# A change to a kernel

A Trainium2 kernel in raw Bass. Each change is traced through the code before it is run; then its result is given, and at the end why.

## The inputs

From the reference program:

~~~python
D_MODEL = 1024
BATCH = 1
SEQ = 512
DEPTH = 2
N_MIXERS = 2
N_MLSTM_LAYERS = (DEPTH + N_MIXERS - 1) // N_MIXERS
N_ATTN_LAYERS = DEPTH // N_MIXERS
MLSTM_HEADS = 4
MLSTM_QK_DIM = D_MODEL // (2 * MLSTM_HEADS)
MLSTM_V_DIM = D_MODEL // MLSTM_HEADS
MLSTM_CHUNK = 128
MLSTM_N_GATES = 4 * MLSTM_HEADS
MLSTM_IN_WIDTH = 2 * MLSTM_HEADS * MLSTM_QK_DIM + 2 * D_MODEL + MLSTM_N_GATES
FGATE_BIAS_LO = 3.0
FGATE_BIAS_HI = 6.0
ATTN_HEAD_DIM = 64
ATTN_Q_HEADS = D_MODEL // ATTN_HEAD_DIM
ATTN_KV_HEADS = 4
ATTN_GROUP = ATTN_Q_HEADS // ATTN_KV_HEADS
WINDOW = 128
ATTN_BLOCK = 128
ATTN_IN_WIDTH = (ATTN_Q_HEADS + 2 * ATTN_KV_HEADS) * ATTN_HEAD_DIM
ROPE_THETA = 10000.0
D_FF = -(-(8 * D_MODEL) // (3 * 256)) * 256
EPS = 1e-6
N_HEADS_A = 8
HEAD_DIM_A = 64
KV_LATENT = 256
IDX_HEADS = 8
IDX_DIM = 64
TOPK_MAX = 256
Q_BLOCK = 128
SSM_D_INNER = 1024
SSM_HEADS = 16
SSM_HEAD_DIM = SSM_D_INNER // SSM_HEADS
SSM_GROUPS = 2
SSM_STATE = 128
SSM_CONV = 4
SSM_CHUNK = 128
def setup_inputs(seed=0):
    out = dict(first_inputs(seed))
    for name, value in second_inputs(seed + 1).items():
        if name != "x":
            out[name + "_2"] = value
    return out
def setup_inputs(seed=0):
    import zlib
    import numpy as np
    out = dict(_drawn_inputs(seed))
    spreads = {}
    factors = {'attn_sink': 8.0,
     'l0_kv_norm_2': 8.0,
     'l0_ssm_norm_2': 2.859,
     'l0_ffn_norm_2': 3.407,
     'l1_conv_norm_2': 2.698,
     'l1_ffn_norm_2': 6.102,
     'final_norm_2': 2.826}
    for name, (base, spread) in spreads.items():
        noise = np.random.default_rng([zlib.crc32(name.encode()), seed]).standard_normal(out[name].shape)
        drawn = base * np.exp(spread * noise) if base else spread * noise
        out[name] = __import__('jax').numpy.asarray(drawn.astype(out[name].dtype))
    for name, factor in factors.items():
        out[name] = (out[name] * factor).astype(out[name].dtype)
    return out
~~~

## The kernel

This version passes the check below. Parts that the changes do not touch are left out, as marked.

~~~python
from contextlib import ExitStack
import numpy as np
import concourse.bass as bass
from concourse import mybir
F32 = mybir.dt.float32
F32R = mybir.dt.float32r
BF16 = mybir.dt.bfloat16
I32 = mybir.dt.int32
ALU = mybir.AluOpType
ACT = mybir.ActivationFunctionType
AX_X = mybir.AxisListType.X
ds = bass.ds
P = 128
S = 512
# ... lines 15 to 22 left out
MH, MDK, MDV = 4, 128, 256
AH, AKV, AHD, WINDOW = 16, 4, 64, 128
# ... lines 25 to 27 left out
def build(nc, A, out, stop_after=99):
    def rows(w, kt0, nk, c0, n):
        return w[kt0 * P:(kt0 + nk) * P, c0:c0 + n].rearrange("(k p) n -> p k n", p=P)
    panels, groups = [], []
    first_panel, first_group = {}, {}
# ... lines 33 to 57 left out
    panel(w, 0, engine="dve", parts=[(0, g0, MH), (32, g0 + 2 * MH, MH), (P, g0 + MH, MH), (P + 32, g0 + 3 * MH, MH)])
# ... lines 59 to 75 left out
    for j in range(4):
        parts = []
        for t in (2 * j, 2 * j + 1):
            for half in range(2):
                head = 8 * (t // 4) + 4 * half + t % 4
# ... lines 81 to 87 left out
    panel(w, 0, engine="dve", parts=[(0, o_ik, HDA), (HDA, o_ik, HDA), (P, o_iw, NHA), (P + 32, o_dt, SH)])
# ... lines 89 to 121 left out
    group_panel, n = [], 0
# ... lines 123 to 139 left out
    drained_at = [None] * len(groups)
    emptied = {"act": 0, "dve": 0, "gate": 0}
    for g, (_, e) in enumerate(groups):
        if e in emptied:
            emptied[e] += 1
            drained_at[g] = (e, emptied[e])
    for name, norm in OUT_NORM.items():
        for c in range(D // PW):
            drained_at[first_group[name] + c] = ("stream", 4 * norm + c + 1)
    for j in range(6):
        drained_at[first_group["s_xbc"] + j] = ("conv", 2 * j + 2)
    for name in FFN:
        for j in range(NPAIR):
            drained_at[first_group[name + "_up"] + 2 * j + 1] = ("unit", unit_of[name] + j + 1)
    ctx = ExitStack()
    with ctx:
        def sem(name):
            return ctx.enter_context(nc.semaphore(name))
# ... lines 158 to 161 left out
        def put(name, shape, dt=F32):
            size = int(np.prod(shape[1:])) * (2 if dt == BF16 else 4)
            t = nc.alloc_sbuf_tensor_at(name, shape, dt, offset=cursor[0])
            cursor[0] = (cursor[0] + size + 63) // 64 * 64
            assert cursor[0] <= top, (name, cursor[0] - top)
            return t
# ... lines 168 to 174 left out
        sq = put("sq", [P, 2, S])
        tmp = put("tmp", [P, 2, S])
        rstd = put("rstd", [P, S])
        ident = put("ident", [P, P])
        ones = put("ones", [P, P])
        cols = put("cols", [P, 98])
        cols2 = put("cols2", [P, 84])
# ... lines 182 to 189 left out
        wrow = put("wrow", [98, P])
        wrow2 = put("wrow2", [84, P])
# ... lines 192 to 207 left out
        w_q = put("w_q", [P, AH, S], F32R)
        w_khi = put("w_khi", [P, AKV, S], F32R)
        w_klo = put("w_klo", [P, AKV, S], F32R)
        w_v = put("w_v", [P, NT, AKV * AHD])
        w_o = put("w_o", [P, NT, AH * AHD])
        w_mask = put("w_mask", [P, 3 * P])
        w_sink = put("w_sink", [P, AH])
# ... lines 215 to 222 stand in the diff
        w_ang = put("w_ang", [P, S])
        w_int = put("w_int", [P, S], I32)
        w_perm = put("w_perm", [P, P])
# ... lines 226 to 280 left out
        bank = ctx.enter_context(nc.psum_tensor("bank", [P, 8, 512], F32))
        SUM = 7
        SCORE_BANKS = (0, 1, 6, 7)
        w_landed = [sem(f"w_landed{i}") for i in range(2)]
        hi_split = sem("hi_split")
        lo_split = sem("lo_split")
        w_used = sem("w_used")
# ... lines 288 to 293 stand in the diff
        t_ready = sem("t_ready")
        t_hi = sem("t_hi")
        t_lo = sem("t_lo")
        drained = {"act": sem("drained_act"), "dve": sem("drained_dve"), "stream": x_upd, "unit": t_ready,
# ... lines 298 to 301 left out
        dve_chain = sem("dve_chain")
# ... lines 303 to 305 left out
        par_in = sem("par_in")
# ... lines 307 to 309 left out
        cols_done = sem("cols_done")
# ... lines 311 to 341 left out
        w_rot = sem("w_rot")
        w_rope = sem("w_rope")
# ... lines 344 to 370 left out
        drained["conv"] = s_sems["conv"]
        OFF = [0, 512, 896, 1152]
# ... lines 373 to 375 left out
        def spaced(n):
            return n - sum(1 for a in AT_ONCE if a < n)
        def q_head(r, t, half):
            tile = 2 * (r - 1) + t
            return 8 * (tile // 4) + 4 * half + tile % 4
        chained = {"dve": 0, "act": 0, "pool": 0}
        chain_sem = {"dve": dve_chain, "act": act_chain, "pool": pool_chain}
        def link(eng, who, ins):
            chained[who] += 1
            ins.then_inc(chain_sem[who], 1)
            eng.wait_ge(chain_sem[who], chained[who])
        NPAR = 16 * 16
# ... lines 388 to 427 left out
        def _(pe):
            def xn(k):
                return xn_hi[:, k, :], xn_lo[:, k, :]
            def wait_pair(g):
                if g >= 2:
                    e, c = drained_at[g - 2]
                    pe.wait_ge(drained[e], c)
# ... lines 435 to 457 left out
            def project(name, count, unit=None, by_token=False):
                for i in range(count):
                    g = first_group[name] + i
                    wait_pair(g)
                    if by_token:
                        products_by_token(group_panel[g], g)
                    else:
                        products(group_panel[g], KD, 0, xn, g, unit=unit if i == 0 else None)
            def norm_sum(n):
# ... lines 467 to 479 stand in the diff
            def out_proj(name, norm, rhs, unit, kts=((0, KD),)):
                for c in range(D // PW):
                    g = first_group[name] + c
                    wait_pair(g)
                    for i, (kt0, nk) in enumerate(kts):
                        products(group_panel[g] + i, nk, kt0, rhs, g, i == 0, i == len(kts) - 1,
                                 unit=unit if c == 0 else None)
            def ffn(name):
# ... lines 488 to 492 left out
                def half(j, i, first=False):
                    if i == 0:
                        if dg or not first:
                            pe.wait_ge(drained["gate"], j + dg)
# ... lines 497 to 661 left out
            def turn_out(o, unit, count, out_sem, value):
                pe.wait_ge(out_sem, value)
                for k in range(count):
                    if k >= 2:
                        pe.wait_ge(t_lo, unit + k - 1)
                    for t in range(NT):
                        mm = pe.transpose(bank[:, k % 2, t * P:(t + 1) * P], o[:, t, k * P:(k + 1) * P], ident[:])
                    mm.then_inc(t_ready, 1)
                pe.wait_ge(t_lo, unit + count)
# ... lines 671 to 680 stand in the diff
                pe.wait_ge(w_factor, 1)
                for t in range(NT):
# ... lines 683 to 688 stand in the diff
                    wait_pair(g)
                    products(group_panel[g], KD, 0, xn, g)
                    if j >= 1:
                        rotate(j)
                rotate(4)
                g = first_group["a_out"]
                wait_pair(g)
                wait_pair(g + 1)
                pe.wait_ge(w_qklo, 6)
                attention(w_quads, w_names, w_sem, before=lambda Q: Q == 8 and pe.wait_ge(w_qklo, 10))
                turn_out(w_o, unit_of["a_h"], KD, w_sem["out"], len(w_quads))
                out_proj("a_out", 3, xn, unit_of["a_h"])
            def renorm():
                norm_sum(5)
            def sparse_and_scan():
# ... lines 704 to 707 left out
                for t in range(NT):
                    mm = pe.transpose(bank[:, 6, t * 48:(t + 1) * 48], s_row[:, 0, t * P:(t + 1) * P], ident[0:48, 0:48])
                mm.then_inc(q["iwt"], 1)
                pe.wait_ge(q["rows"], 5)
                pe.wait_ge(q["iwc"], 1)
                for t in range(NT):
                    pe.transpose(bank[:, 6, (2 * t) * 48:(2 * t + 1) * 48], s_row[:, 1, t * P:(t + 1) * P], ident[0:48, 0:48])
                    mm = pe.transpose(bank[:, 6, (2 * t + 1) * 48:(2 * t + 2) * 48], s_run[:, OFF[t]:OFF[t] + P],
                                      ident[0:48, 0:48])
# ... lines 717 to 727 left out
                pe.wait_ge(q["sq"], 1)
# ... lines 729 to 735 left out
                for i in range(8):
# ... lines 737 to 742 left out
                    mm.then_inc(q["kv"], 1)
# ... lines 744 to 780 left out
                def head(h):
# ... lines 782 to 794 left out
                for h in range(SH):
                    if h + 1 < SH:
                        spread(h + 1)
                    head(h)
# ... lines 799 to 804 left out
            def short_conv():
                for j in range(12):
                    g = first_group["c_in"] + j
                    wait_pair(g)
                    products(group_panel[g], KD, 0, xn, g, unit=unit_of["n7"] if j == 0 else None)
                    if j == 0:
# ... lines 811 to 819 stand in the diff
                    pe.wait_ge(x_upd, (k - 4) // 2 + 1)
# ... lines 821 to 826 stand in the diff
            if "f0" in todo:
                ffn("f0")
            if "a" in todo:
# ... lines 830 to 850 left out
        def _(act):
            def split_hi(n):
# ... lines 853 to 856 left out
                act.activation(w_hi[n % 2][:, 0:nk, :], w_raw[n % 2][:, 0:nk, :], ACT.Copy).then_inc(hi_split, 1)
# ... lines 858 to 860 left out
            def wait_group(g):
                act.wait_ge(w_used, group_panel[g] + groups[g][0])
            def pair(g):
                return bank[:, 2 * (g % 2):2 * (g % 2) + 2, :]
            def unit_hi(u, dst):
                act.wait_ge(t_ready, u + 1)
                act.activation(dst, tmp[:, u % 2, :], ACT.Copy).then_inc(t_hi, 1)
            def squares(r):
# ... lines 869 to 875 stand in the diff
                    act.wait_ge(sum_closed, r // 4)
                c = 2 * (r % 4)
                act.activation(sq[:], xT[:, c:c + 2, :], ACT.Square).then_inc(sq_done, 1)
            def root(n):
                act.wait_ge(sum_closed, n + 1)
                act.activation(rstd[:], bank[:, SUM, :], ACT.Sqrt, bias=eps_col[:, 0:1], scale=1.0 / D)\
# ... lines 882 to 886 left out
            def weighted_units(n, last, beside=False):
                if not beside:
                    act.wait_ge(w_used, last + 1)
                for k in range(KD):
                    unit_hi(unit_of[f"n{n}"] + k, xn_hi[:, k, :])
                    if k == 5:
                        squares(4 * n + 3)
                next_hi(last)
            def ffn(name):
# ... lines 896 to 898 left out
                def pairs(j, first=False):
                    act.wait_ge(w_landed[n % 2], j * 16 + (landed_at[n] + 16))
                    act.wait_ge(w_used, j * 2 + (n + 1))
                    act.activation(w_hi[n % 2][:], w_raw[n % 2][:], ACT.Copy).then_inc(hi_split, 1)
                    if first:
                        root(nrm)
                    act.wait_ge(drained["gate"], j + (dg + 1))
                    act.activation(sq[:], sq[:], ACT.Silu).then_inc(silu_done, 1)
                    act.wait_ge(t_ready, j + (u + 1))
                    act.activation(a_hi[:, ds(j * 2, 2), :], tmp[:], ACT.Copy).then_inc(t_hi, 1)
                    act.wait_ge(w_landed[(n + 1) % 2], j * 16 + (landed_at[n + 1] + 16))
                    act.wait_ge(w_used, j * 2 + (n + 2))
                    act.activation(w_hi[(n + 1) % 2][:], w_raw[(n + 1) % 2][:], ACT.Copy).then_inc(hi_split, 1)
# ... lines 912 to 924 left out
            def mlstm():
                norm(0)
                for j in range(2):
                    g = first_group["m_q"] + j
                    wait_group(g)
                    act.activation(m_qT[:, 2 * j:2 * j + 2, :], pair(g), ACT.Copy, scale=float(MDK) ** -0.5)\
                       .then_inc(drained["act"], 1)
# ... lines 932 to 945 left out
                for j in range(2):
                    g = first_group["m_k"] + j
                    wait_group(g)
                    act.activation(m_kT[:, 2 * j:2 * j + 2, :], pair(g), ACT.Copy).then_inc(drained["act"], 1)
# ... lines 950 to 952 left out
                for j in range(4):
                    g = first_group["m_o"] + j
                    wait_group(g)
                    act.activation(m_oT[:, 2 * j:2 * j + 2, :], pair(g), ACT.Sigmoid).then_inc(drained["act"], 1)
# ... lines 957 to 997 left out
            def attention(quads, m, q):
# ... lines 999 to 1010 left out
                def copy(e):
# ... lines 1012 to 1016 left out
                    act.activation(m["pt"][e % 2][:, 0:nb, :], bank[:, 2 + e % 2, 0:u["n"]].rearrange("p (j t) -> p j t", t=P),
                                   ACT.Copy).then_inc(q["pt_act"], 1)
# ... lines 1019 to 1028 left out
            def turn_out(unit, count, hi):
                for k in range(count):
                    act.wait_ge(t_ready, unit + k + 1)
                    act.activation(hi[:, k, :], bank[:, k % 2, :], ACT.Copy).then_inc(t_hi, 1)
            def window_attention():
                act.wait_ge(w_used, first_panel["a_k"])
                act.dma_start(w_int[:], A["positions"][0].partition_broadcast(P)).then_inc(w_par, 16)
                act.dma_start(w_freq[:], A["inv_freq"]).then_inc(w_par, 16)
# ... lines 1037 to 1057 stand in the diff
                    if r >= 1:
                        turned_hi(r - 1)
                    next_hi(group_panel[g])
                raw_pair(first_group["a_k"], 0)
                root(2)
                act.wait_ge(w_arg, 1)
                act.activation(w_cos[:], w_cos[:], ACT.Sin).then_inc(w_trig, 1)
                act.wait_ge(w_arg, 2)
                act.activation(w_sin[:], w_sin[:], ACT.Sin).then_inc(w_trig, 1)
                next_hi(first_panel["a_v"])
# ... lines 1068 to 1072 left out
                for c in range(3):
                    squares(12 + c)
# ... lines 1075 to 1080 left out
            def sparse_and_scan():
# ... lines 1082 to 1100 left out
                def queries(name, dst, done):
                    for j in range(2):
                        g = first_group[name] + j
                        wait_group(g)
                        act.activation(dst[:, 2 * j:2 * j + 2, :], pair(g), ACT.Copy).then_inc(drained["act"], 1)
                        act.wait_ge(drained["act"], drained_at[g][1])
# ... lines 1107 to 1117 left out
                act.activation(sq[:], pair(g), ACT.Square).then_inc(q["sq"], 1)
                act.activation(s_ckv[:], pair(g), ACT.Copy).then_inc(drained["act"], 1)
                next_hi(group_panel[g])
                act.wait_ge(q["sum"], 1)
                act.activation(rstd[:], bank[:, 6, :], ACT.Sqrt, bias=eps_col[:, 0:1], scale=1.0 / LAT).then_inc(q["std"], 1)
                queries("s_q", s_qT, "q")
                for i in range(8):
                    act.wait_ge(q["kv"], i + 1)
                    dst = s_kT[:, i, :] if i < 4 else s_v[:, i - 4, :]
                    act.activation(dst, bank[:, 4 + i % 2, :], ACT.Copy).then_inc(q["kvd"], 1)
                act.wait_ge(q["score"], len(INDEX))
                for j in range(6):
# ... lines 1130 to 1133 left out
                    for t in range(2):
                        k = 2 * j + t
                        act.activation(s_acc[:, t, :], pair(g)[:, t, :], ACT.Identity, scale=cols2[:, 36 + k:37 + k],
                                       bias=cols2[:, 48 + k:49 + k]).then_inc(q["tap"], 1)
# ... lines 1138 to 1142 left out
                for j in range(4):
                    g = first_group["s_z"] + j
                    wait_group(g)
                    act.activation(s_z[:, 2 * j:2 * j + 2, :], pair(g), ACT.Silu).then_inc(drained["act"], 1)
# ... lines 1147 to 1154 left out
                def decays(h):
                    if h >= 2:
                        act.wait_ge(q["y"], h - 1)
                    for i, parts in enumerate((((0, 0),), ((1, 0), (3, 384)), ((2, 0),))):
                        x = 3 * h + i
                        act.wait_ge(q["bc"], x + 1)
                        for j, o in parts:
                            n = S - j * P
                            last = act.activation(s_dec[h % 2][:, OFF[j]:OFF[j] + n], bank[:, x % 4, o:o + n], ACT.Exp,
                                                  bias=s_col[:, j, 1, 32 + h:33 + h])
                        last.then_inc(q["dec"], 1)
                def square_y(t):
# ... lines 1167 to 1169 left out
                    act.activation(sq[:, t % 2, :], s_xbc[:, t, :], ACT.Square).then_inc(q["ysq"], 1)
# ... lines 1171 to 1189 left out
            def short_conv():
                for j in range(4):
# ... lines 1192 to 1195 left out
                    act.activation(c_gate[:], pair(g), ACT.Copy).then_inc(drained["act"], 1)
# ... lines 1197 to 1203 left out
                for c in range(3):
                    squares(32 + c)
# ... lines 1206 to 1209 left out
            for src in (A["norm_mix_w"][0], A["norm_ffn_w"][0], A["norm_mix_w"][1], A["norm_ffn_w"][1],
                        A["norm_final_w"], A["l0_attn_norm_2"], A["l0_ffn_norm_2"], A["l1_conv_norm_2"],
                        A["l1_ffn_norm_2"], A["final_norm_2"], A["mlstm_norm_w"][0], A["l0_ssm_norm_2"]):
                act.dma_start(wrow[r:r + KD, :], src.rearrange("(k p) -> k p", p=P)).then_inc(par_in, 16)
                r += KD
            act.dma_start(wrow[r:r + 2, :], A["l0_kv_norm_2"].rearrange("(k p) -> k p", p=P)).then_inc(par_in, 16)
            act.dma_start(wrow2[0:48, :], A["l0_conv_w_2"].rearrange("t (k p) -> (t k) p", p=P)).then_inc(par_in, 16)
            act.dma_start(wrow2[48:60, :], A["l0_conv_b_2"].rearrange("(k p) -> k p", p=P)).then_inc(par_in, 16)
            act.dma_start(wrow2[60:84, :], A["l1_conv_w_2"].rearrange("t (k p) -> (t k) p", p=P)).then_inc(par_in, 16)
            for d in range(2):
                for which in range(2):
# ... lines 1221 to 1231 stand in the diff
            if "a" in todo:
                window_attention()
            if "f1" in todo:
# ... lines 1235 to 1247 left out
        def _(dve):
            def split_lo(n):
                dve.wait_ge(hi_split, n + 1)
                nk = panels[n][0]
                dve.tensor_tensor(w_lo[n % 2][:, 0:nk, :], w_raw[n % 2][:, 0:nk, :],
                                  w_hi[n % 2][:, 0:nk, :].bitcast(F32), ALU.subtract).then_inc(lo_split, 1)
            def next_lo(n):
                if n + 2 < NPAN:
                    split_lo(n + 2)
            def wait_group(g):
                dve.wait_ge(w_used, group_panel[g] + groups[g][0])
            def pair(g):
                return bank[:, 2 * (g % 2):2 * (g % 2) + 2, :]
            def unit_lo(u, hi, lo):
                dve.wait_ge(t_hi, u + 1)
                dve.tensor_tensor(lo, tmp[:, u % 2, :], hi.bitcast(F32), ALU.subtract).then_inc(t_lo, 1)
            def add_stream(g, c):
# ... lines 1265 to 1270 stand in the diff
                u = unit_of[f"n{n}"]
                for k in range(KD + 1):
                    if k < KD:
                        if u + k >= 2:
                            dve.wait_ge(t_lo, u + k - 1)
                        dve.scalar_tensor_tensor(out=tmp[:, (u + k) % 2, :], in0=xT[:, k, :],
                                                 scalar=cols[:, 8 * n + k:8 * n + k + 1], in1=rstd[:],
# ... lines 1278 to 1280 left out
            def weighted_units(n, g, last, beside=False):
                u = unit_of[f"n{n}"]
                def unit(k):
                    dve.wait_ge(t_lo, u + k - 1)
                    dve.tensor_scalar(tmp[:, (u + k) % 2, :], xT[:, k, :], cols[:, 8 * n + k:8 * n + k + 1], None,
# ... lines 1286 to 1296 left out
            def ffn(name):
# ... lines 1298 to 1301 left out
                def pairs(j, first=False):
# ... lines 1303 to 1309 left out
                    dve.tensor_tensor(sq[:], pair(g), factor, ALU.mult).then_inc(drained["gate"], 1)
# ... lines 1311 to 1313 left out
                    dve.tensor_tensor(tmp[:], sq[:], pair(g + 1), ALU.mult).then_inc(up_read, 1)
                    dve.wait_ge(up_read, j + (ds_ + 1))
                    dve.tensor_tensor(tmp[:], tmp[:], factor, ALU.mult).then_inc(t_ready, 1)
# ... lines 1317 to 1334 left out
            def mlstm():
# ... lines 1336 to 1338 left out
                for d in range(2):
                    r = 32 * d
                    last = dve.tensor_tensor(small[:, 40 + MH * d:40 + MH * (d + 1)], ident[:, r:r + MH],
                                             ident[:, 64 + r:64 + r + MH], ALU.add)
                    link(dve, "dve", last)
                for i in range(2 * MH):
                    dve.tensor_scalar(m_sel[:, i, :], ones[0:100, :], small[0:100, 40 + i:41 + i], -1.0,
# ... lines 1346 to 1354 left out
                for d in range(2):
                    last = dve.tensor_scalar(m_row[rr[d], 1, :], bank[rr[d], b + 1, :], m_bg[rr[d], 1:2], 0.0,
                                             ALU.add, ALU.min)
                    dve.tensor_scalar(m_row[rr[d], 2, :], bank[rr[d], b, :], m_bg[rr[d], 0:1], None, ALU.add)
                link(dve, "dve", dve.engine_nop())
                dve.engine_nop().then_inc(drained["dve"], 1)
# ... lines 1361 to 1366 stand in the diff
                for d in range(2):
                    link(dve, "dve", dve.tensor_tensor(m_row[rr[d], 2, :], m_row[rr[d], 2, :], m_row[rr[d], 1, :], ALU.subtract))
                for d in range(2):
                    link(dve, "dve", dve.tensor_tensor_scan(way(m_row[rr[d], 3, :], d), way(m_row[rr[d], 2, :], d),
                                                            way(m_row[rr[d], 2, :], d), 0.0, ALU.max, ALU.max))
                for d in range(2):
                    dve.tensor_tensor(m_row[rr[d], 1, :], m_row[rr[d], 1, :], m_row[rr[d], 3, :], ALU.add).then_inc(m_gates, 1)
                for d in range(2):
                    link(dve, "dve", dve.tensor_copy(m_max[rr[d], :], m_row[rr[d], 3, :]))
# ... lines 1376 to 1382 stand in the diff
                    g = first_group["m_v"] + j
                    wait_group(g)
                    dve.tensor_copy(m_v[:, :, j, 0:MDV], pair(g).rearrange("p b (t n) -> p (b t) n", t=2))\
                       .then_inc(drained["dve"], 1)
                    next_lo(group_panel[g])
                for j in range(4):
                    next_lo(first_panel["m_o"] + j)
# ... lines 1390 to 1406 left out
                def numerator(h, i):
# ... lines 1408 to 1422 left out
                    dve.scalar_tensor_tensor(out=hs, in0=bank[:, b + 1, 0:MDV], scalar=rec[:, 1:2], in1=hs,
                                             op0=ALU.mult, op1=ALU.add).then_inc(m_hsum, 1)
                    dve.engine_nop().then_inc(m_rel, 1)
                def mean_square(h):
                    o = 4 + 4 * (h % 2)
                    dve.wait_ge(m_ss, NT * (h + 1))
                    dve.tensor_scalar(small[:, 24 + 4 * (h % 2):28 + 4 * (h % 2)], small[:, o:o + 4], 1.0 / MDV, EPS,
                                      ALU.mult, ALU.add).then_inc(m_ms, 1)
                def scale(h):
                    dve.wait_ge(m_rs, h + 1)
                    for t in range(NT):
                        last = dve.tensor_scalar(m_hs[:, h % 2, t, :], m_hs[:, h % 2, t, :],
                                                 small[:, 32 + 4 * (h % 2) + t:33 + 4 * (h % 2) + t], None, ALU.mult)
                    last.then_inc(m_hn, 1)
# ... lines 1437 to 1529 left out
            def window_attention():
# ... lines 1531 to 1535 left out
                for b in range(4):
                    dve.memset(w_sign[b * 32:(b + 1) * 32, :], 1.0 if b % 2 else -1.0)
                    last = dve.tensor_copy(w_perm[:, b * 32:(b + 1) * 32], ident[:, (b ^ 1) * 32:((b ^ 1) + 1) * 32])
                last.then_inc(w_ready, 1)
# ... lines 1540 to 1543 left out
                for turn, shift, dst in ((0.25, np.pi / 2, w_cos), (0.0, 0.0, w_sin)):
# ... lines 1545 to 1550 left out
                    dve.tensor_scalar(dst[:], w_t2[:], -PI, None, ALU.max).then_inc(w_arg, 1)
                    if dst is w_cos:
                        dve.wait_ge(w_arg, 1)
                        next_lo(first_panel["a_k"])
                dve.wait_ge(w_arg, 2)
                dve.wait_ge(std_done, 3)
                dve.reciprocal(rstd[:], rstd[:]).then_inc(w_factor, 1)
                dve.wait_ge(w_factor, 1)
                g = first_group["a_v"]
# ... lines 1560 to 1562 left out
                dve.tensor_tensor(w_v[:], pair(g).rearrange("p b (t n) -> p (b t) n", t=2),
                                  w_rcol[:].unsqueeze(2).to_broadcast([P, NT, PW]), ALU.mult).then_inc(drained["dve"], 1)
                next_lo(first_panel["a_v"])
                dve.wait_ge(w_trig, 2)
                link(dve, "dve", dve.tensor_tensor(w_cos[:], w_cos[:], rstd[:], ALU.mult))
                link(dve, "dve", dve.scalar_tensor_tensor(out=w_sin[:], in0=w_sin[:], scalar=w_sign[:, 0:1], in1=rstd[:],
# ... lines 1569 to 1601 stand in the diff
                for c in range(3):
                    add_stream(first_group["a_out"] + c, c)
                    next_lo(first_panel["a_out"] + c)
                weighted_units(3, first_group["a_out"] + 3, first_panel["a_out"] + 3)
            def renorm():
                dve.wait_ge(std_done, 5)
                link(dve, "dve", dve.reciprocal(rstd[:], rstd[:]))
                for c in range(4):
                    for k in (2 * c, 2 * c + 1):
# ... lines 1611 to 1616 stand in the diff
                norm(5)
                g = first_group["s_misc"]
                dve.wait_ge(q["zero"], 1)
# ... lines 1620 to 1622 left out
                dve.tensor_copy(s_row[32:48, 0, :], bank[32:48, 2 * (g % 2) + 1, :]).then_inc(drained["dve"], 1)
                dve.wait_ge(drained["dve"], drained_at[g][1])
                dve.engine_nop().then_inc(q["row"], 1)
                next_lo(group_panel[g])
                next_lo(first_panel["s_iq"])
# ... lines 1628 to 1631 left out
                link(dve, "dve", dve.tensor_scalar(s_row[r, 2, :], s_row[r, 0, :], s_par[r, 0:1], 0.0, ALU.add, ALU.max))
                dve.tensor_tensor(s_row[r, 1, :], s_row[r, 1, :], s_row[r, 2, :], ALU.add).then_inc(q["rows"], 1)
                dve.wait_ge(q["rows"], 1)
                link(dve, "dve", dve.tensor_scalar(s_row[r, 2, :], s_row[r, 1, :], s_par[r, 2:3], -1.0, ALU.mult, ALU.mult))
                for j in range(NT):
                    n = S - j * P
                    dve.tensor_tensor_scan(s_run[r, OFF[j]:OFF[j] + n], ones[r, 0:1].to_broadcast([16, n]), s_row[r, 2, j * P:S],
                                           0.0, ALU.mult, ALU.add).then_inc(q["rows"], 1)
# ... lines 1640 to 1649 left out
                for i, (c, h) in enumerate(INDEX):
# ... lines 1651 to 1655 left out
                    else:
                        dve.scalar_tensor_tensor(out=x, in0=s_relu[:, i % 2, 0:n], scalar=s_iw[:, c, h:h + 1], in1=x,
                                                 op0=ALU.mult, op1=ALU.add).then_inc(q["score"], 1)
# ... lines 1659 to 1681 left out
                dve.wait_ge(drained["act"], drained_at[first_group["s_ckv"]][1])
                for t in range(2):
                    dve.scalar_tensor_tensor(out=s_ckv[:, t, :], in0=s_ckv[:, t, :], scalar=cols[:, 96 + t:97 + t],
                                             in1=rstd[:], op0=ALU.mult, op1=ALU.mult).then_inc(q["norm"], 1)
# ... lines 1686 to 1689 left out
                for j in range(6):
                    g = first_group["s_xbc"] + j
                    for tap in (2, 1, 0):
                        sh = 3 - tap
                        for t in range(2):
# ... lines 1695 to 1697 left out
                            last = dve.scalar_tensor_tensor(out=s_acc[:, t, sh:S], in0=pair(g)[:, t, 0:S - sh],
# ... lines 1699 to 1702 left out
                            else:
                                last.then_inc(q["conv"], 1)
# ... lines 1705 to 1708 left out
                dve.tensor_copy(s_identb[:], ident[:]).then_inc(q["sel"], 1)
# ... lines 1710 to 1714 left out
                dve.wait_ge(q["rows"], 5)
# ... lines 1716 to 1738 left out
                def gate(t):
                    dve.wait_ge(q["y"], 2 * t + 2)
                    dve.scalar_tensor_tensor(out=s_xbc[:, t, :], in0=s_xbc[:, t, :], scalar=s_par[:, 8 + t:9 + t],
                                             in1=bank[:, 4 + t % 2, :], op0=ALU.mult, op1=ALU.add).then_inc(q["yd"], 1)
# ... lines 1743 to 1768 left out
            def short_conv():
                for j in range(4):
# ... lines 1771 to 1777 left out
                    dve.wait_ge(drained["act"], drained_at[g][1])
                    dve.tensor_tensor(c_u[:], c_gate[:], pair(g + 1), ALU.mult).then_inc(drained["dve"], 1)
                    dve.wait_ge(drained["dve"], drained_at[g + 1][1])
# ... lines 1781 to 1784 left out
                    for tap in (2, 1, 0):
                        sh = 2 - tap
                        for t in range(2):
                            k = 2 * j + t
                            wcol = cols2[:, 60 + 8 * tap + k:61 + 8 * tap + k]
                            if tap == 2:
                                last = dve.tensor_scalar(c_acc[:, t, :], c_u[:, t, :], wcol, None, ALU.mult)
                            else:
                                last = dve.scalar_tensor_tensor(out=c_acc[:, t, sh:S], in0=c_u[:, t, 0:S - sh], scalar=wcol,
# ... lines 1794 to 1798 left out
                    for t in range(2):
                        last = dve.tensor_tensor(tmp[:, (u + t) % 2, :], c_acc[:, t, :], pair(g + 2)[:, t, :], ALU.mult)
                    last.then_inc(drained["dve"], 1)
                    dve.wait_ge(drained["dve"], drained_at[g + 2][1])
                    for t in range(2):
                        b = (u + t) % 2
                        dve.tensor_tensor(tmp[:, b, :], tmp[:, b, :], rstd[:], ALU.mult).then_inc(t_ready, 1)
                    for t in range(2):
                        unit_lo(u + t, c_hi[:, 2 * j + t, :], c_lo[:, 2 * j + t, :])
                    next_lo(group_panel[g] + 2)
                for c in range(3):
                    add_stream(first_group["c_out"] + c, c)
                    next_lo(first_panel["c_out"] + c)
                weighted_units(8, first_group["c_out"] + 3, first_panel["c_out"] + 3, beside=True)
# ... lines 1813 to 1827 stand in the diff
                ffn("f0")
            if "a" in todo:
                window_attention()
# ... lines 1831 to 1843 left out
            link(dve, "dve", dve.reciprocal(rstd[:], rstd[:]))
# ... lines 1845 to 1856 left out
        def _(pool):
            pool.memset(ones[:], 1.0).then_inc(consts, 1)
# ... lines 1859 to 1884 left out
            def add_squares(n):
                for c in range(3):
                    pool.wait_ge(sq_done, 4 * n + c + 1)
                    if c == 0:
                        pool.tensor_tensor(rstd[:], sq[:, 0, :], sq[:, 1, :], ALU.add).then_inc(sq_added, 1)
                    else:
                        pool.wait_ge(sq_added, 3 * spaced(n) + c)
                        link(pool, "pool", pool.tensor_tensor(rstd[:], rstd[:], sq[:, 0, :], ALU.add))
                        pool.tensor_tensor(rstd[:], rstd[:], sq[:, 1, :], ALU.add).then_inc(sq_added, 1)
# ... lines 1894 to 1897 left out
            if "a" in todo:
                pool.wait_ge(sum_closed, 3)
# ... lines 1900 to 1909 left out
            if "s" in todo:
                q = s_sems
                pool.wait_ge(sum_closed, 6)
# ... lines 1913 to 1940 left out
def layout(inputs):
# ... lines 1942 to 1944 left out
    half = AHD // 2
# ... lines 1946 to 1960 left out
~~~

## The check

Each version is built for the chip and then run in the instruction-level simulator with its race detector on. The run must end, and the outputs must be finite and agree with the reference within bounds. A version can fail by a data race, a semaphore race, a deadlock, NaN or inf, wrong values, a read of memory that it has not written, or a refusal by the build. The simulator fills memory that was never written with NaN and refuses most reads of bytes that still belong to an earlier tile. The race detector takes semaphore waits and drains, with what follows from them, as order. Queue order serves between TensorE's matmuls and transposes, except in the row-tile case below; on another engine it does not order a compute instruction's write after an earlier compute instruction's read, whatever the distance. It also counts as data races, when nothing orders them, two engines on one PSUM bank and 32-partition quadrant, reads included; two matmuls from different row tiles of one tiling mode into one bank and quadrant; and two Pool instructions in which different Q7 cores both read or both write the same 16 partitions, the cores being counted from each operand's start partition. A wait on an engine's compute instruction covers its earlier compute instructions. Most reads of SBUF or PSUM bytes last written under another tensor's name are refused, padding included.

## Change 1, to the kernel above

~~~diff
--- before.py
+++ after.py
@@ -215,8 +215,8 @@
         w_rcol = put("w_rcol", [P, NT])
         w_st = put("w_st", [P, 96])
         w_tail = cursor[0]
-        w_raw2 = put("w_raw2", [P, 2, S])
-        w_t1 = put("w_t1", [P, 2, S])
+        w_raw2 = put("w_raw2", [P, 4, S])
+        w_t1 = put("w_t1", [P, 4, S])
         w_t2 = put("w_t2", [P, S])
         w_cos = put("w_cos", [P, S])
         w_sin = put("w_sin", [P, S])
@@ -288,6 +288,7 @@
         x_upd = sem("x_upd")
         sq_done = sem("sq_done")
         sq_added = sem("sq_added")
+        sq_paired = sem("sq_paired")
         sq_summed = sem("sq_summed")
         sum_closed = sem("sum_closed")
         std_done = sem("std_done")
@@ -467,13 +468,13 @@
                 if n >= 1:
                     pe.wait_ge(std_done, n)
                 if n in AT_ONCE:
-                    for c in range(3):
-                        pe.wait_ge(sq_done, 4 * n + c + 1)
-                        pe.matmul(bank[:, SUM, :], ones[:], sq[:, 0, :], start=c == 0, stop=False)
-                        pe.matmul(bank[:, SUM, :], ones[:], sq[:, 1, :], start=False, stop=False).then_inc(sq_summed, 1)
-                else:
-                    pe.wait_ge(sq_added, 3 * spaced(n) + 3)
-                    pe.matmul(bank[:, SUM, :], ones[:], rstd[:], start=True, stop=False)
+                    for c in range(4):
+                        pe.wait_ge(sq_paired, 4 * (n - spaced(n)) + c + 1)
+                        pe.matmul(bank[:, SUM, :], ones[:], tmp[:, c % 2, :], start=c == 0, stop=c == 3)\
+                          .then_inc(sq_summed if c < 3 else sum_closed, 1)
+                    return
+                pe.wait_ge(sq_added, 3 * spaced(n) + 3)
+                pe.matmul(bank[:, SUM, :], ones[:], rstd[:], start=True, stop=False)
                 pe.wait_ge(sq_done, 4 * n + 4)
                 pe.matmul(bank[:, SUM, :], ones[:], sq[:, 0, :], start=False, stop=False)
                 pe.matmul(bank[:, SUM, :], ones[:], sq[:, 1, :], start=False, stop=True).then_inc(sum_closed, 1)
@@ -671,10 +672,11 @@
             def window_attention():
                 def rotate(r):
                     for t in range(2):
+                        slot = 2 * (r % 2) + t
                         pe.wait_ge(w_rawd, 2 * r + t + 1)
-                        if r >= 1:
-                            pe.wait_ge(w_rope, 2 * (r - 1) + t + 1)
-                        pe.matmul(bank[:, 4 + t, :], w_perm[:], w_raw2[:, t, :], start=True, stop=True).then_inc(w_rot, 1)
+                        if r >= 2:
+                            pe.wait_ge(w_rope, 2 * (r - 2) + t + 1)
+                        pe.matmul(bank[:, 4 + slot, :], w_perm[:], w_raw2[:, slot, :], start=True, stop=True).then_inc(w_rot, 1)
                 project("a_k", 1, unit=unit_of["n2"])
                 norm_sum(2)
                 project("a_v", 1, by_token=True)
@@ -683,6 +685,8 @@
                     mm = pe.transpose(bank[:, 6, t * P:(t + 1) * P], rstd[:, t * P:(t + 1) * P], ident[:])
                 mm.then_inc(w_fturned, 1)
                 pe.wait_ge(w_ready, 1)
+                g = first_group["a_v"]
+                pe.wait_ge(drained["dve"], drained_at[g][1])
                 rotate(0)
                 for j in range(4):
                     g = first_group["a_q"] + j
@@ -811,9 +815,6 @@
                         norm_sum(7)
                 out_proj("c_out", 8, lambda k: (c_hi[:, k, :], c_lo[:, k, :]), unit_of["c_h"])
             pe.wait_ge(consts, 5)
-            pe.wait_ge(par_in, NPAR)
-            pe.transpose(bank[:, 4, 0:98], wrow[:], ident[0:98, 0:98])
-            pe.transpose(bank[:, 5, 0:84], wrow2[:], ident[0:84, 0:84]).then_inc(started, 1)
             pe.wait_ge(x_in, 16)
             for k in range(KD):
                 if k >= 4:
@@ -821,6 +822,9 @@
                 for t in range(NT):
                     mm = pe.transpose(bank[:, k % 4, t * P:(t + 1) * P], x_tok[:, t, k * P:(k + 1) * P], ident[:])
                 mm.then_inc(xt_turned, 1)
+            pe.wait_ge(par_in, NPAR)
+            pe.transpose(bank[:, 4, 0:98], wrow[:], ident[0:98, 0:98])
+            pe.transpose(bank[:, 5, 0:84], wrow2[:], ident[0:84, 0:84]).then_inc(started, 1)
             norm_sum(0)
             pe.wait_ge(x_upd, 4)
             mlstm()
@@ -869,7 +873,7 @@
                 act.wait_ge(x_upd, r + 1)
                 n = r // 4
                 if r % 4 and n in AT_ONCE:
-                    act.wait_ge(sq_summed, 3 * (n - spaced(n)) + r % 4)
+                    act.wait_ge(sq_paired, 4 * (n - spaced(n)) + r % 4)
                 elif r % 4:
                     act.wait_ge(sq_added, 3 * spaced(n) + r % 4)
                 elif r:
@@ -1037,21 +1041,22 @@
                 act.dma_start(w_sink[:], A["attn_sink"][0].partition_broadcast(P)).then_inc(w_par, 16)
                 def turned_hi(r):
                     for t in range(2):
+                        slot = 2 * (r % 2) + t
                         act.wait_ge(w_rope, 2 * r + t + 1)
                         for half in range(2):
                             rows = slice(64 * half, 64 * half + 64)
                             if r == 0:
                                 for out_rows in (slice(0, 64), slice(64, 128)):
-                                    last = act.activation(w_khi[out_rows, 2 * t + half, :], w_t1[rows, t, :], ACT.Copy)
+                                    last = act.activation(w_khi[out_rows, 2 * t + half, :], w_t1[rows, slot, :], ACT.Copy)
                             else:
-                                last = act.activation(w_q[rows, q_head(r, t, half), :], w_t1[rows, t, :], ACT.Copy)
+                                last = act.activation(w_q[rows, q_head(r, t, half), :], w_t1[rows, slot, :], ACT.Copy)
                         last.then_inc(w_qkhi, 1)
                 def raw_pair(g, r):
                     wait_group(g)
-                    if r >= 1:
-                        act.wait_ge(w_rope, 2 * r)
+                    if r >= 2:
+                        act.wait_ge(w_rope, 2 * (r - 1))
                     for t in range(2):
-                        ins = act.activation(w_raw2[:, t, :], bank[:, 2 * (g % 2) + t, :], ACT.Copy)
+                        ins = act.activation(w_raw2[:, 2 * (r % 2) + t, :], bank[:, 2 * (g % 2) + t, :], ACT.Copy)
                         ins.then_inc(w_rawd, 1)
                     act.wait_ge(w_rawd, 2 * r + 2)
                     act.nop().then_inc(drained["act"], 1)
@@ -1221,11 +1226,11 @@
                     o = 2 * MH * d + MH * which
                     act.dma_start(m_bg[32 * d:32 * d + MH, which:which + 1],
                                   A["mlstm_b_gate"][0, o:o + MH].rearrange("(h a) -> h a", a=1)).then_inc(bg_in, 16)
+            for r in range(4):
+                squares(r)
             split_hi(0)
             split_hi(1)
             act.wait_ge(bg_in, 64)
-            for r in range(4):
-                squares(r)
             mlstm()
             if "f0" in todo:
                 ffn("f0")
@@ -1265,6 +1270,11 @@
                 wait_group(g)
                 dve.tensor_tensor(xT[:, 2 * c:2 * c + 2, :], pair(g), xT[:, 2 * c:2 * c + 2, :], ALU.add)\
                    .then_inc(x_upd, 1)
+            def pair_squares(n, c):
+                dve.wait_ge(sq_done, 4 * n + c + 1)
+                if c >= 2:
+                    dve.wait_ge(sq_summed, 3 * (n - spaced(n)) + c - 1)
+                dve.tensor_tensor(tmp[:, c % 2, :], sq[:, 0, :], sq[:, 1, :], ALU.add).then_inc(sq_paired, 1)
             def norm(n):
                 dve.wait_ge(std_done, n + 1)
                 link(dve, "dve", dve.reciprocal(rstd[:], rstd[:]))
@@ -1361,6 +1371,7 @@
                 dve.wait_ge(m_soft, 2)
                 for d in range(2):
                     link(dve, "dve", dve.tensor_tensor(m_row[rr[d], 0, :], m_row[rr[d], 1, :], m_row[rr[d], 0, :], ALU.subtract))
+                next_lo(group_panel[g])
                 for d in range(2):
                     link(dve, "dve", dve.tensor_tensor_scan(way(m_row[rr[d], 1, :], d), way(m_row[rr[d], 4, :], d),
                                                             way(m_row[rr[d], 0, :], d), 0.0, ALU.mult, ALU.add))
@@ -1376,7 +1387,6 @@
                 for d in range(2):
                     dve.tensor_tensor(m_max[64 + 32 * d:64 + 32 * d + MH, :], m_row[rr[d], 3, :],
                                       m_max[rr[d], :].bitcast(F32), ALU.subtract).then_inc(m_selr, 1)
-                next_lo(group_panel[g])
                 for j in range(2):
                     next_lo(first_panel["m_k"] + j)
                 for j in range(4):
@@ -1569,33 +1579,37 @@
                                                           op0=ALU.mult, op1=ALU.mult))
                 def rope(r):
                     for t in range(2):
+                        slot = 2 * (r % 2) + t
                         dve.wait_ge(w_rawd, 2 * r + t + 1)
-                        dve.tensor_tensor(w_t1[:, t, :], w_raw2[:, t, :], w_cos[:], ALU.mult)
+                        dve.tensor_tensor(w_t1[:, slot, :], w_raw2[:, slot, :], w_cos[:], ALU.mult)
                         dve.wait_ge(w_rot, 2 * r + t + 1)
-                        link(dve, "dve", dve.tensor_tensor(w_t2[:], bank[:, 4 + t, :], w_sin[:], ALU.mult))
-                        dve.tensor_tensor(w_t1[:, t, :], w_t1[:, t, :], w_t2[:], ALU.add).then_inc(w_rope, 1)
+                        link(dve, "dve", dve.tensor_tensor(w_t2[:], bank[:, 4 + slot, :], w_sin[:], ALU.mult))
+                        dve.tensor_tensor(w_t1[:, slot, :], w_t1[:, slot, :], w_t2[:], ALU.add).then_inc(w_rope, 1)
                         dve.wait_ge(w_rope, 2 * r + t + 1)
                 def turned_lo(r):
                     for t in range(2):
+                        slot = 2 * (r % 2) + t
                         dve.wait_ge(w_qkhi, 2 * r + t + 1)
                         for half in range(2):
                             rows, across = slice(64 * half, 64 * half + 64), slice(64 - 64 * half, 128 - 64 * half)
                             if r == 0:
                                 kv = 2 * t + half
                                 for out_rows in (rows, across):
-                                    last = dve.tensor_tensor(w_klo[out_rows, kv, :], w_t1[rows, t, :],
+                                    last = dve.tensor_tensor(w_klo[out_rows, kv, :], w_t1[rows, slot, :],
                                                              w_khi[rows, kv, :].bitcast(F32), ALU.subtract)
                             else:
                                 head = q_head(r, t, half)
-                                last = dve.tensor_tensor(w_q[across, head, :], w_t1[rows, t, :],
+                                last = dve.tensor_tensor(w_q[across, head, :], w_t1[rows, slot, :],
                                                          w_q[rows, head, :].bitcast(F32), ALU.subtract)
                         last.then_inc(w_qklo, 1)
                     dve.wait_ge(w_qklo, 2 * r + 2)
                 rope(0)
                 for j in range(4):
                     next_lo(first_panel["a_q"] + j)
-                    turned_lo(j)
+                    if j < 3:
+                        turned_lo(j)
                     rope(j + 1)
+                turned_lo(3)
                 turned_lo(4)
                 attention(w_quads, w_names, w_sem)
                 turn_out(unit_of["a_h"], KD, xn_hi, xn_lo)
@@ -1611,6 +1625,9 @@
                         last = dve.scalar_tensor_tensor(out=xT[:, k, :], in0=xT[:, k, :], scalar=cols[:, 32 + k:33 + k],
                                                         in1=rstd[:], op0=ALU.mult, op1=ALU.mult)
                     last.then_inc(x_upd, 1)
+                    if c:
+                        pair_squares(5, c - 1)
+                pair_squares(5, 3)
                 dve.wait_ge(x_upd, 24)
             def sparse_and_scan():
                 q = s_sems
@@ -1813,15 +1830,18 @@
             dve.memset(eps_col[:], EPS).then_inc(zeroed, 1)
             dve.memset(m_v[:, :, :, MDV:MDV + 1], 1.0).then_inc(zeroed, 1)
             dve.memset(half_col[:], -0.5).then_inc(zeroed, 1)
-            split_lo(0)
-            split_lo(1)
-            dve.wait_ge(started, 1)
-            dve.tensor_copy(cols[:], bank[:, 4, 0:98]).then_inc(cols_done, 1)
-            dve.tensor_copy(cols2[:], bank[:, 5, 0:84]).then_inc(cols_done, 1)
             for r in range(4):
                 dve.wait_ge(xt_turned, 2 * r + 2)
                 b = (2 * r) % 4
                 dve.tensor_copy(xT[:, 2 * r:2 * r + 2, :], bank[:, b:b + 2, :]).then_inc(x_upd, 1)
+                if r:
+                    pair_squares(0, r - 1)
+            pair_squares(0, 3)
+            dve.wait_ge(started, 1)
+            dve.tensor_copy(cols[:], bank[:, 4, 0:98]).then_inc(cols_done, 1)
+            dve.tensor_copy(cols2[:], bank[:, 5, 0:84]).then_inc(cols_done, 1)
+            split_lo(0)
+            split_lo(1)
             dve.wait_ge(cols_done, 2)
             mlstm()
             if "f0" in todo:
~~~

### Trace

1. The hunks in order.
 - `w_raw2`, `w_t1`: two slots become four (+4 KiB per partition each).
 - New semaphore `sq_paired`.
 - `norm_sum`, `AT_ONCE` branch: four matmuls from `tmp` into bank 7, gated by `sq_paired`, raising `sq_summed` three times and `sum_closed` once.
 - `rotate`: `slot = 2 * (r % 2) + t`, bank `4 + slot`, wait on `w_rope` of r-2.
 - PE `window_attention`: new wait on the drain of `a_v` before `rotate(0)`.
 - PE start: the `wrow` transposes move behind the `x_tok` transposes.
 - ACT `squares`: waits on `sq_paired`, not `sq_summed`.
 - ACT `turned_hi`, `raw_pair`: slots, and a wait one round looser.
 - ACT start: `squares` move ahead of `split_hi`.
 - DVE `pair_squares` is new.
 - DVE `next_lo(group_panel[g])` in `mlstm` moves earlier.
 - DVE `rope`, `turned_lo`: slots, and `turned_lo(3)` moves after `rope(4)`.
 - DVE `renorm` and start: `pair_squares` calls; column copies and `split_lo` later.

2. Space: two tensors grow by 8 KiB in all, after `w_tail`. `top` and the neighbouring layout are left out, so no total can be formed.

3. Is `tmp` reused too early inside one sum? `pair_squares(n, c)` writes `tmp[:, c % 2, :]`. For norm 0: c=0 and c=1 need `sq_done` 1 and 2; c=2 also waits `sq_summed` 1, which the c=0 matmul raises; c=3 waits 2. PE waits `sq_paired` 1, 2, 3, 4. Each slot is rewritten only after its matmul completed.

4. Is `sq` overwritten while DVE adds it? ACT `squares(1)` waits `sq_paired` 1, `squares(3)` waits 3. For n=5, if `AT_ONCE` is 0 and 5 (its line is left out), the base is 4, so `squares(21)` waits 5 and DVE's `pair_squares(5, 0)` gives 5. The counts meet. `squares(4)` waits `sum_closed` 1, which follows the fourth matmul and so the fourth add.

5. Does the start deadlock? DVE copies r=0 and r=1, then `pair_squares(0, 0)` needs `sq_done` 1; ACT's `squares(0)` needs only `x_upd` 1. At r=3, `pair_squares(0, 2)` needs `sq_summed` 1, for which PE must have finished the x transposes (last wait `x_upd` 2) and passed `par_in`, fed by DMAs issued earlier on ACT. No cycle. The copies of banks 4 and 5 now come after the pairs, but DVE does them, and waits `cols_done` 2, before `mlstm()` makes any unit; PE products need those units.

6. Who used `tmp` before `pair_squares(5, 0)`? The last units of the preceding feed-forward, read by ACT and DVE. PE products wait for their low parts, `add_stream` waits `w_used`, and `std_done` 5 follows that sum. `renorm` begins with `dve.wait_ge(std_done, 5)`, so the chain orders those reads.

7. Can the earlier `next_lo` hang? It waits `hi_split` of panel `group_panel[g] + 2`. The ACT line that makes it, and its place beside the gate work, is left out; the printed lines show no cycle.

8. Rotation slots in SBUF. `raw_pair(2)` writes slots 0 and 1 after `w_rope` 2, by which time DVE has read them in `rope(0)` and has waited for `w_rot` 2, so PE's read is over too. `rope(2)` writes `w_t1` slots 0 and 1 after `turned_lo(0)` and its wait `w_qklo` 2, while `turned_hi(0)` precedes that through `w_qkhi`. `rope(4)` comes after `turned_lo(2)` likewise. These close.

9. Rotation slots in PSUM at entry. r=0 uses banks 4 and 5; r=1 uses 6 and 7; r=2 uses 4 and 5; r=3 uses 6 and 7; r=4 uses 4 and 5. Bank 7 is `SUM`, last read by ACT's `root(2)`. PE has waited `w_factor` 1, which DVE raises after `std_done` 3, so that read is over. Bank 6 held the turned `rstd`; the added wait on `drained["dve"]` comes after DVE's use of `w_rcol` for `w_v`. So entering banks 6 and 7 is ordered.

10. Rotation slots in PSUM at the far end: who uses banks 6 and 7 next? `SCORE_BANKS = (0, 1, 6, 7)`, the score banks of `attention(w_quads, ...)`. PE's queue runs `rotate(3)`, `rotate(4)`, `wait_pair(g)`, `wait_pair(g + 1)`, `pe.wait_ge(w_qklo, 6)`, `attention`. The last reader of banks 6 and 7 is DVE in `rope(3)`: `dve.tensor_tensor(w_t2[:], bank[:, 4 + slot, :], w_sin[:], ALU.mult)` with slots 2 and 3, whose completion shows as `w_rope` 7 and 8.

11. Does any of PE's waits imply `w_rope` 8? `rotate(4)` waits `w_rope` 5 and 6 and `w_rawd` 9 and 10. The two `wait_pair` calls ask for the drains of a_q groups 2 and 3, raised by ACT's `raw_pair(3)` and `raw_pair(4)`. `raw_pair(4)` now waits `w_rope` 2*(4-1) = 6, and raises its drain before `turned_hi(3)`, which would wait 7 and 8. The remaining wait is `w_qklo` 6, the end of `turned_lo(2)`. DVE's order is now `turned_lo(2)`, `rope(3)`, `rope(4)`, `turned_lo(3)`, `turned_lo(4)`. So `w_qklo` 6 comes just before `rope(3)` starts. None of the waits covers bank 6 or 7.

12. Could a wait inside `attention` close it? Its PE body is left out. The printed `before` waits `w_qklo` 10 only at `Q == 8`, which shows that earlier quads are meant to start on heads 0 to 7, ready at `w_qklo` 6. The name of the tuple and the word quads suggest four score tiles at once, one per bank. DVE enters its own `attention` only after `turned_lo(4)`, so a wait on a softmax result would close it for later scores, but the first scores into banks 6 and 7 precede any such result. In the version before the change, rotations stayed in banks 4 and 5, so this wait did not need to cover 6 and 7.

13. The effect: PE may write scores into banks 6 and 7 while DVE still has to read the rotated pair there. The Trainium skill's PSUM page says TensorE writing and VectorE reading one bank and quadrant together is a collision, and the checker counts it as a race even without overlap in time. Banks 4 and 5 were last read by `rope(4)` before the change too.

14. Weighing: the sum by pairs, the start-up order and the SBUF slots close on printed waits. Banks 6 and 7 between `rope(3)` and the first quad's scores have no printed order. This should be reported as a data race in PSUM, with wrong scores possible only behind it.

Verdict before the run: it fails with a data race (chance of passing: 10 in 100).

### Result

The version failed with a data race.

~~~text
PsumBankConflict: PSUM bank conflict (core 0): DVE READ(bank) and the earlier PE WRITE(bank) both use PSUM bank 6, partitions 0-31, and nothing orders them: the earlier instruction is PE instruction #3136 and engine DVE is only synchronized with PE instructions through #3127.
Prior Instruction I-2892 :  PE Matmult out=[dt.float32@bank_set+3072:[[4096, 128], [1, 256]]] in=[dt.float32r@w_klo_90_set:[[2048, 128], [1, 256]], dt.float32r@w_q_88_set+1024:[[8192, 128], [1, 128]]] start_tensor_calc=False stop_tensor_calc=True tile_size=(128, 128) tile_position=(0, 0)  update:S[w_scores]++1
Current Instruction I-10756 : DVE TensorTensor wait:S[w_rot]>=7 out=[dt.float32@w_t2_99_set:[[512, 128], [1, 512]]] in=[dt.float32@bank_set+3072:[[4096, 128], [1, 512]], dt.float32@w_sin_101_set:[[512, 128], [1, 512]]] op=AluOpType.mult  update:S[dve_chain]++1
~~~

## Trying a fix

Steps 10 to 12 found this: PE #3136 scores into bank 6 (offset 3072), while DVE, synchronized through #3127, reads `rotate(3)`'s result (`w_rot` 7). PE needs `w_rope` 8 before `attention`; this also covers bank 7, and delays less than `w_qklo` 8.

~~~diff
--- before.py
+++ after.py
@@ -700,4 +700,5 @@
                 wait_pair(g + 1)
                 pe.wait_ge(w_qklo, 6)
+                pe.wait_ge(w_rope, 8)
                 attention(w_quads, w_names, w_sem, before=lambda Q: Q == 8 and pe.wait_ge(w_qklo, 10))
                 turn_out(w_o, unit_of["a_h"], KD, w_sem["out"], len(w_quads))
~~~

`w_rope` 8 is raised after `rope(3)` has read banks 6 and 7. Its inputs, `w_rawd` 8 and `w_rot` 8, come from work that does not need the new wait, so no cycle appears. The later counts 9 and 10 follow on the same engine. Banks 4 and 5 keep their earlier order. What remains open is a fault hidden further on, in the second sum by pairs or in left-out overlapping layouts. Chance of passing: 86 in 100.

The patched version passed the check.

The run confirms that the added wait cures the reported conflict and brings no deadlock. It gives up some overlap: scores into banks 0 and 1 now also wait for `rope(3)`. A wait before the first score into bank 6 or 7 would be narrower, but its place is in the left-out body of `attention`. The pair sums and the start-up order passed along, without a test of their own. The patched version was not run on a chip.

## Why change 1 failed

The check's rule on one PSUM bank and quadrant decides this, reads included. Before the change the rotations stayed in banks 4 and 5, outside `SCORE_BANKS`, which kept them apart from the scores. A chip would be exposed too: the Trainium skill's PSUM page says such a collision raises an error and mostly gives the reader wrong data, and an early score also overwrites the rotated values. Whether the timing meets on a chip is not run.

The trace in hindsight. The verdict before the run was right. Steps 10 and 11 decided it, and they hold. Step 12 rested on the left-out body of `attention`; the message settles that its scores reach bank 6 without a wait that covers the read. Step 4 rested on the left-out `AT_ONCE`, step 7 on a left-out ACT line; the patched version leaves both places unchanged and passed.

To carry over. When a rotating buffer is widened into PSUM banks that a later phase also uses, check that the later phase's first write into each added bank is ordered after the last read of that bank, since a wait that sufficed for the old banks may come too early.
